# A change to a kernel

A Trainium2 kernel in raw Bass. Each change is traced through the code before it is run; then its result is given, and at the end why.

## The inputs

From the reference program:

~~~python
D_MODEL = 1024
BATCH = 1
SEQ = 512
DEPTH = 1
POOL_WIDTH = D_MODEL // 2
POOL_WINDOWS = (2, 4, 8, 16)
N_POOL_GROUPS = len(POOL_WINDOWS)
POOL_GROUP = POOL_WIDTH // N_POOL_GROUPS
N_HEADS = 8
HEAD_DIM = 64
ATTN_WIDTH = N_HEADS * HEAD_DIM
MOBA_BLOCK = 256
MOBA_TOPK = 3
Q_CHUNK = 32
D_FF = 4 * D_MODEL
N_BRANCHES = 2
IN_WIDTH = POOL_WIDTH + 3 * ATTN_WIDTH + N_BRANCHES * D_MODEL
EPS = 1e-6
NEG = -1e30
DEPTH_2 = 2
N_MIXERS = 2
N_DIFF_LAYERS = (DEPTH_2 + 1) // 2
N_SWA_LAYERS = DEPTH_2 // 2
DIFF_HEADS = 8
DIFF_HEAD_DIM = D_MODEL // DIFF_HEADS // 2
DIFF_Q_BLOCK = 128
SWA_Q_HEADS = 16
SWA_KV_HEADS = 4
SWA_GROUP = SWA_Q_HEADS // SWA_KV_HEADS
SWA_HEAD_DIM = D_MODEL // SWA_Q_HEADS
WINDOW = 128
SWA_BLOCK = WINDOW
ROPE_DIM = 64
ROPE_THETA = 10000.0
D_FF_2 = 2816
CONV_WIDTH = 3
PLE_DIM = 256
_drawn_inputs = setup_inputs
def setup_inputs(seed=0):
    out = dict(first_inputs(seed))
    for name, value in second_inputs(seed + 1).items():
        if name != "x":
            out[name + "_2"] = value
    return out
def setup_inputs(seed=0):
    import zlib
    import numpy as np
    out = dict(_drawn_inputs(seed))
    spreads = {}
    factors = {'norm_mix_pre': 3.202,
     'b_gate': 25.634,
     'pool_scale': 11.615,
     'norm_mix_post': 11.205,
     'norm_mlp_pre': 17.527,
     'norm_mlp_post': 13.638,
     'ple_norm_2': 52.101,
     'diff_lambda_2': 5.525,
     'diff_subln_2': 9.155,
     'swa_sinks_2': 29.904,
     'ffn_conv_b_2': 14.106,
     'attn_norm_2': 2.691,
     'ffn_norm_2': 5.331}
    for name, (base, spread) in spreads.items():
        noise = np.random.default_rng([zlib.crc32(name.encode()), seed]).standard_normal(out[name].shape)
        drawn = base * np.exp(spread * noise) if base else spread * noise
        out[name] = __import__('jax').numpy.asarray(drawn.astype(out[name].dtype))
    for name, factor in factors.items():
        out[name] = (out[name] * factor).astype(out[name].dtype)
    return out
~~~

## The kernel

This version passes the check below. Parts that the changes do not touch are left out, as marked.

~~~python
from contextlib import ExitStack
import numpy as np
import concourse.bass as bass
from concourse import mybir
F = mybir.dt.float32
R = mybir.dt.float32r
I32 = mybir.dt.int32
ACT = mybir.ActivationFunctionType
ALU = mybir.AluOpType
AX = mybir.AxisListType.X
S = 512
NC = 8
# ... lines 13 to 36 left out
    def mark(self, key, by=1):
        self.n += by
        self.at[key] = self.n
        return self.sem, by
# ... lines 41 to 43 left out
    def wait_ge(self, signal, key):
        value = 0 if isinstance(self.e, Count) else signal.at[key]
        if self.seen.get(signal.name, 0) < value:
            self.seen[signal.name] = value
            self.e.wait_ge(signal.sem, value)
class Count:
    def wait_ge(self, *a, **k):
        return self
# ... lines 52 to 54 left out
class Pool:
    def __init__(self, views):
        self.views, self.free = dict(enumerate(views)), [(i, ()) for i in range(len(views))]
    def get(self):
        assert self.free, "no buffer is free"
        i, events = self.free.pop(0)
        return i, self.views[i], tuple(events)
    def release(self, i, *events):
        self.free.append((i, events))
# ... lines 64 to 70 left out
        self.free = [x for x in self.free if x[0] < first]
# ... lines 72 to 74 left out
        return tuple(t for _, ts in gone for t in ts)
# ... lines 76 to 92 left out
class Machine:
    def __init__(self, nc, ctx):
        def sb(name, shape, dt):
            return ctx.enter_context(nc.sbuf_tensor(name, shape, dt))
# ... lines 97 to 101 left out
        self.ssq = sb("ssq", [128, S], F)
        self.rb = sb("rb", [128, S], F)
# ... lines 104 to 106 left out
        self.ones = sb("ones", [128, 2], F)
        self.vec = sb("vec", [128, NV], F)
        self.sm = sb("sm", [128, 96], F)
# ... lines 110 to 113 left out
        self.banks = [ctx.enter_context(nc.psum_tensor(f"b{i}", [128, S], F)) for i in range(8)]
# ... lines 115 to 122 left out
    def vc(self, name, i):
        return self.vec[:, V_COLS[name] + i:V_COLS[name] + i + 1]
STB = 7
# ... lines 126 to 153 left out
def gpsimd_program(e, m, table):
    w = Lane(e)
    w_high, w_low, low, els = (m.sig(k) for k in ("w_high", "w_low_p", "low_p", "elem_p"))
    for n, (kind, a) in enumerate(table):
        if kind == "constants":
            e.memset(m.ident[:, :], 0.0).then_inc(*els.mark((n, 0)))
            e.memset(m.ones[:, :], 1.0).then_inc(*els.mark((n, 1)))
            w.wait_ge(els, (n, 0))
            e.affine_select(out=m.ident[:, :], in_=m.ident[:, :], compare_op=ALU.not_equal, fill=1.0, base=0,
                            pattern=[[-1, 128]], channel_multiplier=1).then_inc(*els.mark(n))
# ... lines 164 to 172 left out
        elif kind == "sum_square" and a[3] == "p":
# ... lines 174 to 176 left out
            e.tensor_tensor(m.ssq[:, :], m.ssq[:, :], q, ALU.add).then_inc(*els.mark(n))
        elif kind == "rope" and a[6] == "p":
# ... lines 179 to 181 left out
            e.tensor_tensor(sh, sh, sr, ALU.mult).then_inc(*els.mark((n, 0)))
            w.wait_ge(m.sig("rope_v"), (n, 1))
            w.wait_ge(els, (n, 0))
            e.tensor_tensor(t1, t1, sh, ALU.add).then_inc(*els.mark(n))
        elif kind == "silu":
            z, y, conv = a
            w.wait_ge(m.sig("act"), n)
            e.tensor_tensor(y, y, z, ALU.mult).then_inc(*els.mark(n))
        elif kind == "normalize" and a[2] == "p":
            p, su, _, inverse = a
            w.wait_ge(*inverse)
            e.tensor_scalar(p, p, su, 1.0, ALU.mult, ALU.mult).then_inc(*els.mark(n))
def scalar_program(e, m, table):
    w = Lane(e)
    w_high, high, square, act, soft = (m.sig(k) for k in ("w_high", "high", "square", "act", "soft_a"))
    for n, (kind, a) in enumerate(table):
        if kind == "warm":
            w.wait_ge(*a[0])
            e.activation(m.sm[:, 94:95], m.ones[:, 0:1], ACT.Copy).then_inc(*act.mark(n))
# ... lines 201 to 206 left out
        elif kind == "round":
            dst, src, made, free, scale = a
            for t in made + free:
                w.wait_ge(*t)
            if scale != 1.0:
                e.activation(src, src, ACT.Copy, scale=scale).then_inc(*high.mark((n, 0)))
                w.wait_ge(high, (n, 0))
            e.activation(dst, src, ACT.Copy).then_inc(*high.mark(n))
        elif kind == "input_high":
            uh, src, g, made, free = a
            for t in made + free:
                w.wait_ge(*t)
            e.activation(uh, src, ACT.Copy, scale=g).then_inc(*high.mark(n))
        elif kind == "square_first":
            src, made, sum_free = a
            for t in made + sum_free:
                w.wait_ge(*t)
            e.activation(m.ssq[:, :], src, ACT.Square).then_inc(*square.mark(n))
        elif kind == "copy_rb":
# ... lines 226 to 229 left out
            e.activation(m.rb[:, :], m.banks[STB][:, :], ACT.Copy).then_inc(*act.mark(n))
# ... lines 231 to 245 left out
        elif kind == "turn_high":
# ... lines 247 to 250 left out
            e.activation(dst, src, ACT.Copy).then_inc(*high.mark(n))
        elif kind == "out_high":
            oh, src, pv_done = a
            w.wait_ge(*pv_done)
            e.activation(oh, src, ACT.Copy).then_inc(*high.mark(n))
        elif kind == "sigmoid":
            z, bias, made = a
            w.wait_ge(*made)
            if bias is None:
                e.activation(z, z, ACT.Sigmoid).then_inc(*act.mark(n))
# ... lines 261 to 268 stand in the diff
        elif kind == "square_relu":
            z, made = a
            w.wait_ge(*made)
            e.activation(z, z, ACT.Square).then_inc(*act.mark(n))
        elif kind == "lambda":
            z, landed = a
            w.wait_ge(m.sig("stat_v"), (n, 1))
            e.activation(z[:, 386:388], z[:, 384:386], ACT.Exp).then_inc(*act.mark(n))
        elif kind == "square_of":
# ... lines 278 to 281 left out
            e.activation(q, z, ACT.Square).then_inc(*square.mark(n))
# ... lines 283 to 292 left out
def tensor_program(e, m, table):
    w = Lane(e)
    mm, score, turned, pv, stat = (m.sig(k) for k in ("mm", "score", "turned", "pv", "stat_t"))
    for n, (kind, a) in enumerate(table):
        if kind == "mm":
# ... lines 298 to 304 left out
            for j, (b, c) in enumerate(places):
                ps = m.banks[b][:, :]
                e.matmul(ps, wh[:, c:c + 128], xh, start=start, stop=False)
                e.matmul(ps, wh[:, c:c + 128], xl, start=False, stop=False)
                last = e.matmul(ps, wl[:, c:c + 128], xh, start=False, stop=stop)
                if stop or j == len(places) - 1:
                    last.then_inc(*mm.mark((n, j)))
# ... lines 312 to 314 left out
        elif kind == "score":
# ... lines 316 to 318 left out
            ps = m.banks[b][:, c0:c0 + nk]
# ... lines 320 to 322 left out
            e.matmul(ps, qh[rr, qs], kl[rr, ks], start=False, stop=True).then_inc(*score.mark(n))
        elif kind == "turn":
            b, src, blocks, free, made = a
# ... lines 326 to 330 left out
        elif kind == "pv":
# ... lines 332 to 335 left out
            for k, (_, kt, lo, hi) in enumerate(parts):
                vs = slice(128 * kt, 128 * kt + 128)
                ph, pl = (pt[z][:, kt, lo:hi] for z in range(2))
                dst = m.banks[b][:, 256 * pr + lo:256 * pr + hi]
                e.matmul(dst, vh[:, vs], ph, start=first, stop=False, skip_group_check=True)
                e.matmul(dst, vh[:, vs], pl, start=False, stop=False, skip_group_check=True)
                x = e.matmul(dst, vl[:, vs], ph, start=False, stop=k == len(parts) - 1, skip_group_check=True)
# ... lines 343 to 354 stand in the diff
            w.wait_ge(*rooted)
            for t in free:
                w.wait_ge(*t)
            for q in range(4):
                x = e.matmul(m.banks[STB][:, 128 * q:128 * q + 128],
                             m.sm[:, col + q:col + q + 1].to_broadcast([128, 128]), m.ident[:, :],
                             start=True, stop=True)
            x.then_inc(*stat.mark(n))
        elif kind == "pool_mm":
# ... lines 364 to 366 left out
            ps = m.banks[b][:, :]
            e.matmul(ps, pwh[:, cs], gh, start=True, stop=False)
            e.matmul(ps, pwh[:, cs], gl, start=False, stop=False)
            e.matmul(ps, pwl[:, cs], gh, start=False, stop=True).then_inc(*mm.mark((n, 0)))
def vector_program(e, m, table):
    w = Lane(e)
    evac, low, soft, els, stat, rope = (m.sig(k) for k in ("evac", "low_v", "soft_v", "elem_v", "stat_v", "rope_v"))
    banks = m.banks
    for n, (kind, a) in enumerate(table):
# ... lines 376 to 382 left out
        elif kind == "input_low":
# ... lines 384 to 386 left out
                w.wait_ge(*t)
            e.scalar_tensor_tensor(out=ul, in0=src, scalar=g, in1=uh.bitcast(F), op0=ALU.mult,
                                   op1=ALU.subtract).then_inc(*low.mark(n))
        elif kind == "sum_square" and a[3] == "v":
            q, squared, sum_ready = a[:3]
            w.wait_ge(*squared)
# ... lines 393 to 399 stand in the diff
                w.wait_ge(*t)
            if eps is None:
                e.tensor_scalar(x, banks[STB][:, 0:4], 1.0 / D, EPS, ALU.mult, ALU.add).then_inc(*stat.mark((n, 0)))
            else:
                w.wait_ge(*eps[1])
                e.scalar_tensor_tensor(out=x, in0=banks[STB][:, 0:4], scalar=1.0 / D, in1=eps[0], op0=ALU.mult,
                                       op1=ALU.add).then_inc(*stat.mark((n, 0)))
            w.wait_ge(stat, (n, 0))
            e.tensor_scalar(m.smi[:, :], x.bitcast(I32), 1, None, ALU.arith_shift_right).then_inc(*stat.mark((n, 1)))
            w.wait_ge(stat, (n, 1))
            e.tensor_scalar(y.bitcast(I32), m.smi[:, :], -1.0, float(0x5F3759DF), ALU.mult,
                            ALU.add).then_inc(*stat.mark((n, 2)))
            k = 2
            for _ in range(3):
                w.wait_ge(stat, (n, k))
                e.tensor_tensor(s, y, y, ALU.mult).then_inc(*stat.mark((n, k + 1)))
                w.wait_ge(stat, (n, k + 1))
                e.scalar_tensor_tensor(out=s, in0=s, scalar=-0.5, in1=x, op0=ALU.mult,
                                       op1=ALU.mult).then_inc(*stat.mark((n, k + 2)))
                w.wait_ge(stat, (n, k + 2))
                e.scalar_tensor_tensor(out=y, in0=s, scalar=1.5, in1=y, op0=ALU.add,
                                       op1=ALU.mult).then_inc(*stat.mark((n, k + 3)))
# ... lines 422 to 455 left out
        elif kind == "sine":
            dst, r, reduced, which = a
            if which:
                w.wait_ge(m.sig("act"), n)
                e.tensor_scalar(dst, dst, m.vc("sgn", 0), None, ALU.mult).then_inc(*rope.mark(n))
        elif kind == "row_max":
# ... lines 462 to 465 left out
            e.reduce_max(nm, banks[b][:, :], AX, negate=True).then_inc(*soft.mark(n))
# ... lines 467 to 474 left out
        elif kind == "combine":
            pa, pb, ratio, scaled = a
            w.wait_ge(*scaled)
            e.scalar_tensor_tensor(out=pa, in0=pb, scalar=ratio, in1=pa, op0=ALU.mult,
                                   op1=ALU.add).then_inc(*soft.mark(n))
        elif kind == "eps_sums":
            dst, sums, summed = a
# ... lines 482 to 485 left out
        elif kind == "mask_min":
# ... lines 487 to 490 left out
            e.tensor_tensor_reduce(p, src, mk, -sl, BIG, ALU.add, ALU.min, nm).then_inc(*soft.mark(n))
# ... lines 492 to 495 left out
        elif kind == "sink_column":
# ... lines 497 to 499 left out
            e.tensor_copy(banks[b][:, 384:385], m.sink8[:, t:t + 1]).then_inc(*soft.mark(n))
# ... lines 501 to 509 left out
        elif kind == "scaled_out":
            z, b, rb, free, mm_done = a
            w.wait_ge(*mm_done)
            w.wait_ge(*rb)
            for t in free:
                w.wait_ge(*t)
            e.tensor_tensor(z, banks[b][:, :], m.rb[:, :], ALU.mult).then_inc(*evac.mark(n))
        elif kind == "scaled_q":
            z, b, gain, rb, free, mm_done = a
            w.wait_ge(*mm_done)
            w.wait_ge(*rb)
            for t in free:
                w.wait_ge(*t)
            e.scalar_tensor_tensor(out=z, in0=banks[b][:, :], scalar=gain, in1=m.rb[:, :], op0=ALU.mult,
                                   op1=ALU.mult).then_inc(*evac.mark(n))
        elif kind == "rope":
            sh, t1, b, mm_done, cr, sr, eng, f1, f2, folded = a
            w.wait_ge(*mm_done)
            for t in f1:
                w.wait_ge(*t)
            e.stream_shuffle(sh, banks[b][:, :], SWAP).then_inc(*rope.mark((n, 0)))
# ... lines 531 to 533 left out
            e.tensor_tensor(t1, banks[b][:, :], cr, ALU.mult).then_inc(*rope.mark((n, 1)))
            if eng == "v":
# ... lines 536 to 538 left out
                e.tensor_tensor(t1, t1, sh, ALU.add).then_inc(*rope.mark(n))
        elif kind == "double":
            dst, src, width, made, free = a
            for t in free:
                w.wait_ge(*t)
            w.wait_ge(*made)
            e.tensor_tensor(dst[:, width:S], src[:, width:S], src[:, 0:S - width], ALU.add).then_inc(*els.mark((n, 0)))
            e.tensor_copy(dst[:, 0:width], src[:, 0:width]).then_inc(*els.mark(n))
        elif kind == "mean":
            dst, src, x, g, made = a
            c = V_COLS["icnt"] + 16 * g
            w.wait_ge(*made)
            e.tensor_tensor(dst[:, 0:16], src[:, 0:16], m.vec[:, c:c + 16], ALU.mult).then_inc(*els.mark((n, 0)))
            w.wait_ge(els, (n, 0))
            e.tensor_tensor(dst[:, 0:16], dst[:, 0:16], x[:, 0:16], ALU.subtract).then_inc(*els.mark((n, 1)))
            e.scalar_tensor_tensor(out=dst[:, 16:S], in0=src[:, 16:S], scalar=1.0 / (2 << g), in1=x[:, 16:S],
                                   op0=ALU.mult, op1=ALU.subtract).then_inc(*els.mark(n))
        elif kind == "pool_scale":
            z, b, g, mm_done, free = a
            w.wait_ge(*mm_done)
            for t in free:
                w.wait_ge(*t)
            e.tensor_scalar(z, banks[b][:, :], m.vc("pool_scale", g), None, ALU.mult).then_inc(*evac.mark(n))
        elif kind == "gated":
            z, b, mm_done, gate_done = a
            w.wait_ge(*mm_done)
            w.wait_ge(*gate_done)
            e.tensor_tensor(z, banks[b][:, :], z, ALU.mult).then_inc(*evac.mark(n))
        elif kind == "merge":
            z, z0, made, made0 = a
            w.wait_ge(*made)
# ... lines 570 to 591 stand in the diff
            w.wait_ge(*mm_done)
            w.wait_ge(*before)
            e.tensor_tensor(dst, banks[b][:, :], dst, ALU.add).then_inc(*evac.mark(n))
        elif kind == "lambda":
            z, landed = a
            w.wait_ge(*landed)
            L = z[:, 0:256].rearrange("p (a b c) -> p a b c", a=2, b=2)
            e.tensor_tensor(z[:, 256:384].rearrange("p (a c) -> p a c", a=2), L[:, :, 0, :], L[:, :, 1, :],
                            ALU.mult).then_inc(*stat.mark((n, 0)))
            w.wait_ge(stat, (n, 0))
            e.reduce_sum(z[:, 384:386], z[:, 256:384].rearrange("p (a b) -> p a b", b=64),
                         AX).then_inc(*stat.mark((n, 1)))
            w.wait_ge(m.sig("act"), n)
            e.tensor_tensor(m.lam, z[:, 387:388], z[:, 386:387], ALU.subtract).then_inc(*stat.mark((n, 2)))
            w.wait_ge(stat, (n, 2))
            e.tensor_scalar(m.lam, m.lam, -0.2, None, ALU.add).then_inc(*stat.mark((n, 3)))
            s = V_COLS["sinks"]
            e.tensor_scalar(m.sink8, m.vec[:, s:s + 16], 8.0, None, ALU.mult).then_inc(*stat.mark((n, 4)))
            e.tensor_scalar(m.subg, m.vc("subln", 0), 0.8, None, ALU.mult).then_inc(*stat.mark(n))
        elif kind == "fold_rope":
            rb, made = a
            w.wait_ge(*rb)
            for t in made:
                w.wait_ge(*t)
            e.tensor_tensor(m.cr, m.rope[:, 0, :], m.rb[:, :], ALU.mult).then_inc(*rope.mark((n, 0)))
            e.tensor_tensor(m.sr, m.rope[:, 1, :], m.rb[:, :], ALU.mult).then_inc(*rope.mark(n))
        elif kind == "residual":
            hk, src, y_done, h_done = a
# ... lines 620 to 623 left out
            e.tensor_tensor(hk, src, hk, ALU.add).then_inc(*evac.mark(n))
        elif kind == "out_copy":
# ... lines 626 to 629 left out
            e.tensor_copy(z, banks[b][:, :]).then_inc(*evac.mark(n))
        elif kind == "out_scale":
            z, spread_done, copied = a
            w.wait_ge(*spread_done)
            w.wait_ge(*copied)
            e.scalar_tensor_tensor(out=z, in0=z, scalar=m.subg, in1=banks[STB][:, :], op0=ALU.mult,
                                   op1=ALU.mult).then_inc(*els.mark(n))
        elif kind == "conv_two":
            y, z, left, right, one, times = a
            w.wait_ge(*one)
            e.scalar_tensor_tensor(out=y[:, 1:S], in0=z[:, 0:S - 1], scalar=left, in1=y[:, 1:S], op0=ALU.mult,
                                   op1=ALU.add).then_inc(*els.mark((n, 0)))
            w.wait_ge(els, (n, 0))
            e.scalar_tensor_tensor(out=y[:, 0:S - 1], in0=z[:, 1:S], scalar=right, in1=y[:, 0:S - 1], op0=ALU.mult,
                                   op1=ALU.add).then_inc(*els.mark((n, 1)))
            if times is not None:
                gate, gated = times
                w.wait_ge(els, (n, 1))
                w.wait_ge(*gated)
                e.tensor_tensor(y, y, gate, ALU.mult).then_inc(*els.mark(n))
            else:
                els.at[n] = els.n
        elif kind == "times":
            z, y, made, copied = a
            w.wait_ge(*made)
            w.wait_ge(*copied)
            e.tensor_tensor(z, z, y, ALU.mult).then_inc(*els.mark(n))
        elif kind == "final":
# ... lines 658 to 661 left out
            e.scalar_tensor_tensor(out=m.h[:, k, :], in0=m.h[:, k, :], scalar=m.vc("final", k),
                                   in1=banks[STB][:, :], op0=ALU.mult, op1=ALU.mult).then_inc(*els.mark(n))
# ... lines 664 to 697 left out
class Schedule:
    def __init__(self, m, A, out, units):
        self.m, self.plan, self.units, self.rows = m, units, [], []
        self.last = {}
# ... lines 702 to 704 left out
    def row(self, kind, *args):
        self.rows.append((kind, args))
        self.begun.append(self.time_of(args))
        return len(self.rows) - 1
# ... lines 709 to 717 left out
    def done(self, engine, name, key):
        n = key[0] if isinstance(key, tuple) else key
        kind, args = self.rows[n]
        start = max(self.clock[engine], self.begun[n] + 0.06)
        took = duration(kind, engine, args)
        self.begun[n] = self.ended[(name, key)] = start + took
        self.clock[engine] = start + max(0.06, took - (0.0 if engine in ("pe", "gp") else 0.09))
        self.last[engine] = (self.m.sig(name), key)
        return self.last[engine]
    def now(self, engine):
        return (self.last[engine],) if engine in self.last else ()
class Flow:
    def __init__(self, sc):
        self.sc, self.products, self.waiting = sc, None, []
    def add(self, process):
# ... lines 733 to 738 left out
    def run(self, products):
        self.products = products
        sc, more = self.sc, True
        while self.waiting or more:
# ... lines 743 to 747 left out
            now = sc.clock["pe"]
# ... lines 749 to 757 left out
            if more:
                step = next(self.products, "end")
                if step == "end":
                    more = False
                    continue
                if step != "idle" or len(self.waiting) != before:
# ... lines 764 to 766 left out
def build(sc, m, A, out):
    h, fa, sm, banks, vec, hl, vc = m.h, m.fa, m.sm, m.banks, m.vec, m.hl, m.vc
    row, done, now, plan = sc.row, sc.done, sc.now, sc.plan
# ... lines 770 to 775 left out
    bank_free = [()] * 8
# ... lines 777 to 810 left out
    launch = flow.add
    def rot(l):
        b = l.pop(0)
        l.append(b)
        return b
# ... lines 816 to 823 left out
    def multiply(unit, places, x, freed, start, stop, evac=None):
        u, parts, split_done = unit
# ... lines 826 to 831 left out
    def linear(name, G, K, rhs, ntiles, evac, lb, first=0):
        kk = 4 // G
        base = first * K // 4
        for g in range(ntiles // G):
            got = banks_of(lb, G)
            while got is None:
                yield "idle"
                got = banks_of(lb, G)
            bs, freed = got
            for ku in range(K // kk):
                unit = next_unit(name, base + g * (K // kk) + ku)
                for q in range(kk):
                    k = ku * kk + q
                    while rhs(k) is None:
                        yield "idle"
                    places = tuple((b, (q * G + j) * 128) for j, b in enumerate(bs))
                    multiply(unit, places, rhs(k), freed, k == 0, k == K - 1,
                             lambda j, b, t: evac(first + g * G + j, b, t))
                    freed = ()
                    yield
    def linear_pairs(name, rhs, ntiles, evac, lb):
        for j in range(ntiles):
            if j % 2 == 0:
                unit = next_unit(name, j // 2)
            got = banks_of(lb, 1)
            while got is None:
                yield "idle"
                got = banks_of(lb, 1)
            (b,), freed = got
            for k in range(2):
                while rhs(k) is None:
                    yield "idle"
                multiply(unit, ((b, (2 * k + j % 2) * 128),), rhs(k), freed, k == 0, k == 1,
                         lambda _, b, t: evac(j, b, t))
                freed = ()
                yield
    T = Pool([m.tmp[:, i, :] for i in range(NT)])
    T.lend([m.gbuf[:, i, :] for i in range(4)])
    def take_back(first):
# ... lines 871 to 879 left out
        return tuple(t for _, ts in gone for t in ts)
    def parts_of(dst, src, made, eng, free, tell, scale=1.0):
        dh, dl = dst
        yield 0, "ac", lambda: (*made, *free())
        hi = done("ac", "high", row("round", dh, src, tuple(made), tuple(free()), scale))
        yield 0, eng, lambda: (hi,)
# ... lines 886 to 893 stand in the diff
        return stat["cols"][col][0]
    def spread(col, rooted):
# ... lines 896 to 914 stand in the diff
        x["sum"] = done("ve", "elem_v", n) if eng == "v" else done("gp", "elem_p", n)
        T.release(i, x["sum"])
# ... lines 917 to 929 stand in the diff
        bank_free[STB] = (x["rb"],)
    def scaled(x, b, tok, need=3):
        yield 0, "v", lambda: (tok, x["rb"]) if x["rb"] and len(T.free) >= need else None
        i, z, free = T.get()
        v = done("ve", "evac", row("scaled_out", z, b, x["rb"], free, tok))
        bank_free[b] = stat["rb_use"] = (v,)
# ... lines 936 to 943 left out
    h_tok = [(load(h[:, 0, :], A["x"][:, 0, :], after=0.0),)]
# ... lines 945 to 957 left out
    def make_u(x, k, gain, free):
        uh, ul = x["slots"][k]
# ... lines 960 to 965 left out
    def input_of(x, k, gain, free):
        launch(make_u(x, k, (gain[0], gain[1] + k), free))
        launch(square(x, h[:, k, :], h_tok[k][0]))
    t_rope = []
    def rope_table(which, shift, add):
# ... lines 971 to 973 left out
        before = (*f1, *f2, *f3)
# ... lines 975 to 982 left out
            v = done("ve", "rope_v", n)
        for i in (i0, i1, i2, i3):
            T.release(i, v)
        t_rope.append(v)
    LB2 = [0, 1]
    LB7 = [0, 1, 2, 3, 4, 5, 6]
# ... lines 989 to 1001 stand in the diff
        while not ready(6):
            yield "idle"
        yield from linear_pairs(name + "d", lambda k: part(6 + k) if ready(6 + k) else None, 8, evac,
                                [0, 1, 2, 3, 4, 5, 6, STB])
    heads_used, scored = set(), set()
    def heads(n, VT, span, O, PTb, P_of, p_done, rank0, per):
# ... lines 1008 to 1011 left out
        def lows(t, i, b, nb, k0, turned):
# ... lines 1013 to 1017 left out
            hi = done("ac", "high", row("turn_high", dst[0], src, turned, free))
# ... lines 1019 to 1022 left out
        def turns_of(t):
            for i in range(4):
# ... lines 1025 to 1029 left out
                lo, hi = span(i)
# ... lines 1031 to 1038 left out
        def products_of(t):
            for pr in range(2):
# ... lines 1041 to 1048 left out
                ready = (*vt, small[(t, 2 * pr)], small[(t, 2 * pr + 1)])
# ... lines 1050 to 1052 left out
                parts = []
# ... lines 1054 to 1065 left out
    def attention_pairs(npairs, Q, KT, VT, span, c0, sinks, mask_of, slope, O, PTb, norm_on):
# ... lines 1067 to 1070 left out
        def soft(t, i, b, score):
            x = tile[(t, i)]
            wide, nb, nm, su = x["wide"], x["nb"], x["nm"], x["su"]
            mk, made = mask_of(t, i)
# ... lines 1075 to 1091 left out
        def scores(p):
            for i in range(4):
# ... lines 1094 to 1100 left out
                lo, hi = span(i)
# ... lines 1102 to 1127 left out
    def attention_diff(n, Q, KT, VT, span, O, PTb):
# ... lines 1129 to 1132 left out
        def soft(t, i, bs, score):
            x = tile[(t, i)]
            a, pb, su, k = x["p"], x["pb"], x["su"], x["k"]
            parts = []
# ... lines 1137 to 1154 left out
        def scores(t):
            for i in range(4):
# ... lines 1157 to 1163 left out
                lo, hi = span(i)
# ... lines 1165 to 1190 left out
    def v_tile(x, dst, key, gate):
        def process(b, tok):
# ... lines 1193 to 1200 left out
            hi = done("ac", "high", row("turn_high", vh, banks[tb][:, :], t, ()))
# ... lines 1202 to 1210 left out
    def rope_tile(dst, key, scale=1.0, gate=always, free=lambda: now("pe"), eng="p", low="p"):
# ... lines 1212 to 1226 left out
    def O1(t, pv_done):
        j, r = t // 2, 64 * (t % 2)
        oh, ol = (z[r:r + 64, :] for z in hl(OO + j))
        src = banks[obk][r:r + 64, :]
        yield 0, "ac", lambda: (pv_done,)
        hi = done("ac", "high", row("out_high", oh, src, pv_done))
        yield 0, "ve", lambda: (hi,)
        lo = done("ve", "low_v", row("out_low", ol, oh, src, hi))
        bank_free[obk] = (lo,)
        o_tok[j] = o_tok.get(j, ()) + (lo,)
    def y_chunk(j):
        return fa[:, j, :]
    y_tok = {}
# ... lines 1240 to 1247 left out
        i, z, free = T.get()
# ... lines 1249 to 1252 left out
    def first_block():
# ... lines 1254 to 1383 left out
        while 7 not in heads_used:
            yield "idle"
        t_heads = now("pe")
        for jj in range(4):
            if jj:
                yield from linear("w_gp", 2, 8, rhs_u, 2, evac_g(0), LB7, first=2 * jj)
                yield from linear("w_ga", 2, 8, rhs_u, 2, evac_g(8), LB7, first=2 * jj)
            if jj == 3:
                t_u_free = now("pe")
# ... lines 1393 to 1432 stand in the diff
                        T.release(i, y)
                        a_tok[(blk, q)] = (y,)
                    yield from parts_of(hl(a_slot(blk, q)), z, (s,), "v", lambda: a_free[blk - 2], tell)
                launch(process())
            return f
        def evac_acc(first, last, yn):
# ... lines 1439 to 1449 left out
        yn3 = None
        for blk in range(NB + 1):
            if blk in (2, 4):
                launch(rope_table(blk // 2 - 1, (0.25, 0.0)[blk // 2 - 1], (float(np.pi / 2), 0.0)[blk // 2 - 1]))
            if blk == 6:
                launch(small_consts())
# ... lines 1456 to 1462 stand in the diff
                a_free[blk - 1] = now("pe")
        return u3
    def residual_to(nxt, u, free):
        def f(j, b, tok):
            v = done("ve", "evac", row("residual", h[:, j, :], banks[b][:, :], (tok,), h_tok[j]))
            h_tok[j] = bank_free[b] = (v,)
            input_of(u, j, nxt, free)
        return f
# ... lines 1471 to 1474 left out
    def second_block_diff(u):
# ... lines 1476 to 1480 left out
        def O2(t, pv_done):
            yield 0, "ve", lambda: (pv_done,) if T.free else None
            i, z, f1 = T.get()
            z_t = done("ve", "evac", row("out_copy", z, obk, pv_done, f1))
            bank_free[obk] = (z_t,)
            yield 0, "ac", lambda: (z_t,) if T.free else None
            j, q, f2 = T.get()
            sq = done("ac", "square", row("square_of", q, z, z_t, f2))
            c = 56 + 4 * (t % 2)
# ... lines 1490 to 1496 stand in the diff
            yield 0, "ve", lambda: (x,)
            w = done("ve", "elem_v", row("out_scale", z, x, z_t))
            bank_free[STB] = (w,)
            def tell(y):
                T.release(i, y)
                o_tok2[t] = (y,)
# ... lines 1503 to 1513 left out
        for t in range(1, 8):
            gate = lambda t=t: t < 2 or t - 2 in scored
            vgate = lambda t=t: t < 2 or t - 2 in heads_used
            base = QK + (t % 2) * 2
            for name, ev in (("d_q", rope_tile(base, ("q2", t), 0.125, gate)), ("d_k", rope_tile(base + 1, ("k2", t), 1.0, gate)),
                             ("d_v", v_tile(u, VV + t % 2, ("v2", t), vgate)))[1 if t == 1 else 0:]:
                yield from linear(name, 1, 8, rhs_u, 1, ev, lb, first=t - (2 if name == "d_q" else 1))
                if lb[-1] == 6:
# ... lines 1522 to 1528 stand in the diff
        gv = {}
        first_lent = len(T.views)
        T.lend([cr, sr], *now("ve"), *now("gp"))
        pts = {}
        def inputs_p(k):
            yield 0, "ac", lambda: () if 3 in a_free and len(T.free) > 4 else None
            i, z, free = T.get()
# ... lines 1536 to 1544 left out
        def evac_conv(b, val):
            def f(j, bk, tok):
                q = j - 4 * b
                ch = j + (FF2 if val else 0)
                left, mid, right = (vc("cw", (l * 3 + z) * 2 * FF2 + ch) for z in range(3))
# ... lines 1550 to 1581 left out
        def up(b):
            G, off = (4, 4 * b) if b < 5 else (2, 20)
            sfx, fst = ("", 4 * b) if b < 5 else ("t", 0)
            for val in (False, True):
                ev = evac_conv(b, val)
                yield from linear(f"f_{'gv'[val]}{l}{sfx}", G, 8, rhs_u, G, lambda j, bk, t: ev(j - fst + off, bk, t),
                                  LB7, first=fst)
# ... lines 1589 to 1593 left out
        def down_last(u_free):
            def evac(j, bk, tok):
# ... lines 1596 to 1624 left out
                yield from down(b - 1)
        yield from up(5)
        u_free = now("pe")
        yield from down(3)
        yield from down_last(u_free)
        pl = {}
        def evac_pp(j, b, tok):
# ... lines 1632 to 1638 stand in the diff
                i, z, v = yield from scaled(pn, b, tok, 2)
                yield 0, "ac", lambda: (v,)
                s = done("ac", "act", row("sigmoid", z, None, v))
                yield 0, "v", lambda: (s, pl[j])
                v = done("ve", "elem_v", row("times", z, y_chunk(j), s, pl[j]))
                v = done("ve", "evac", row("residual", h[:, j, :], z, (v,), h_tok[j]))
                T.release(i, v)
# ... lines 1646 to 1657 left out
    def second_block_sliding(u, crsr_free):
# ... lines 1659 to 1692 left out
        yield from linear("s_first", 4, 8, rhs_u, 4, lambda j, b, t: evac_first[j](0, b, t), [0, 1, 2, 3])
        lb = [6, 0, 1]
        for j in range(8):
            gate = lambda j=j: j < 2 or j - 2 in scored
            yield from linear("s_q", 1, 8, rhs_u, 1, rope_tile(QK + j % 2, ("q3", j), 1.0, gate), lb, first=j)
            if lb[-1] == 6:
# ... lines 1699 to 1705 stand in the diff
        def process():
            yield 0, "v", lambda: (x["spread"],) if x["spread"] else None
            for k in range(NC):
                v = done("ve", "elem_v", row("final", k, x["spread"], h_tok[k]))
                if k % 2:
                    n = row("store", out[:, k - 1:k + 1, :], h[:, k - 1:k + 1, :], v, stored)
# ... lines 1712 to 1720 left out
    flow.run(whole())
    assert plan is None or st["used"] == total
def lay(w, G):
    K, N = w.shape
    kk = 4 // G
    u = w.reshape(K // 128 // kk, kk, 128, N // (128 * G), 128 * G).transpose(3, 0, 2, 1, 4).reshape(-1, 2, 128, 512)
# ... lines 1727 to 1735 stand in the diff
SWA_ORDER = [4 * (2 * (j // 4) + r) + j % 4 for j in range(8) for r in range(2)]
def columns(v):
    v = v.reshape(-1, v.shape[-1])
    return np.concatenate([r.reshape(-1, 128).T for r in v], axis=1)
def shape_constants():
    inv = (np.float32(10000.0) ** (-np.arange(0, 64, 2, dtype=np.float32) / np.float32(64))).astype(np.float32)
# ... lines 1742 to 1755 left out
def layout(i):
# ... lines 1757 to 1780 left out
    a["w_down"] = lay_blocks(i["w_down"][0], 512, 1)
    w = i["diff_w_qkv_2"][0]
    a["d_q"], a["d_k"], a["d_v"] = (lay(half_interleave(w[:, :1024]), 1), lay(half_interleave(w[:, 1024:2048]), 1),
                                    lay(w[:, 2048:], 1))
    wq, wk = half_interleave(w[:, :256]), half_interleave(w[:, 1024:1152])
    a["d_first"] = lay(np.concatenate([w[:, 2048:2176], wq[:, :128], wk, wq[:, 128:]], axis=1), 4)
# ... lines 1787 to 1799 stand in the diff
        a[f"f_v{l}"], a[f"f_v{l}t"] = lay(w[:, 2816:5376], 4), lay(w[:, 5376:], 2)
        w = i["ffn_w_down_2"][l]
        a[f"f_d{l}"], a[f"f_d{l}t"] = lay_blocks(w[:2560], 512, 1), lay(w[2560:], 2)
        a[f"p_p{l}"] = lay(i["ple_w_proj_2"][l], 4)
        w = i["ple_w_gate_2"][l]
        a[f"p_g{l}4"], a[f"p_g{l}1"] = lay(w[:, :512], 4), lay(w[:, 512:], 1)
# ... lines 1806 to 1818 left out
~~~

## The check

Each version is built for the chip and then run in the instruction-level simulator with its race detector on. The run must end, and the outputs must be finite and agree with the reference within bounds. A version can fail by a data race, a semaphore race, a deadlock, NaN or inf, wrong values, a read of memory that it has not written, or a refusal by the build. The simulator fills memory that was never written with NaN and refuses most reads of bytes that still belong to an earlier tile.

## Change 1, to the kernel above

~~~diff
--- before.py
+++ after.py
@@ -261,8 +261,8 @@
             else:
                 e.activation(z, z, ACT.Sigmoid, bias=bias).then_inc(*act.mark(n))
         elif kind == "copy_out":
-            dst, b, mm_done, free = a
-            w.wait_ge(*mm_done)
+            dst, b, made, free = a
+            w.wait_ge(*made)
             for t in free:
                 w.wait_ge(*t)
             e.activation(dst, m.banks[b][:, :], ACT.Copy).then_inc(*act.mark(n))
@@ -343,12 +343,14 @@
                 first = False
             x.then_inc(*pv.mark(n))
         elif kind == "columns":
-            src, made, free = a[0], a[1], a[2]
-            for t in free + made:
-                w.wait_ge(*t)
-            for i in range(4):
-                x = e.matmul(m.banks[STB][:, i:i + 1], src[:, 128 * i:128 * i + 128], m.ones[:, 0:1],
-                             start=True, stop=True)
+            parts, free = a[0], a[1]
+            for t in free:
+                w.wait_ge(*t)
+            for k, (src, made) in enumerate(parts):
+                w.wait_ge(*made)
+                for i in range(4):
+                    x = e.matmul(m.banks[STB][:, i:i + 1], src[:, 128 * i:128 * i + 128], m.ones[:, 0:1],
+                                 start=k == 0, stop=k == len(parts) - 1, skip_group_check=True)
             x.then_inc(*stat.mark(n))
         elif kind == "spread":
             col, rooted, free = a
@@ -393,7 +395,7 @@
             w.wait_ge(*sum_ready)
             e.tensor_tensor(m.ssq[:, :], m.ssq[:, :], q, ALU.add).then_inc(*els.mark(n))
         elif kind == "columns":
-            D, col, sm_free, eps = a[3], a[4], a[5], a[6]
+            D, col, sm_free, eps = a[2], a[3], a[4], a[5]
             x, y, s = m.sm[:, col + 4:col + 8], m.sm[:, col:col + 4], m.sm[:, col + 8:col + 12]
             w.wait_ge(m.sig("stat_t"), n)
             for t in sm_free:
@@ -570,22 +572,23 @@
             w.wait_ge(*made0)
             e.tensor_tensor(z, z, z0, ALU.add).then_inc(*els.mark(n))
         elif kind == "residual_norm":
-            z, y, hk, gain, rb, y_done, free = a
+            b, y, hk, gain, rb, y_done, free = a
+            ps = banks[b][:, :]
             w.wait_ge(*rb)
             w.wait_ge(*y_done)
             for t in free:
                 w.wait_ge(*t)
-            e.tensor_tensor(z, y, m.rb[:, :], ALU.mult).then_inc(*els.mark((n, 0)))
+            e.tensor_tensor(ps, y, banks[STB][:, :], ALU.mult).then_inc(*els.mark((n, 0)))
             w.wait_ge(els, (n, 0))
-            e.scalar_tensor_tensor(out=hk, in0=z, scalar=gain, in1=hk, op0=ALU.mult,
+            e.scalar_tensor_tensor(out=ps, in0=ps, scalar=gain, in1=hk, op0=ALU.mult,
                                    op1=ALU.add).then_inc(*els.mark(n))
         elif kind == "relu":
-            z, b, rb, free, mm_done = a
-            w.wait_ge(*mm_done)
+            z, src, rb, free, made = a
+            w.wait_ge(*made)
             w.wait_ge(*rb)
             for t in free:
                 w.wait_ge(*t)
-            e.scalar_tensor_tensor(out=z, in0=banks[b][:, :], scalar=0.0, in1=m.rb[:, :], op0=ALU.max,
+            e.scalar_tensor_tensor(out=z, in0=src, scalar=0.0, in1=m.rb[:, :], op0=ALU.max,
                                    op1=ALU.mult).then_inc(*evac.mark(n))
         elif kind == "accumulate":
             dst, b, mm_done, before = a
@@ -886,8 +889,8 @@
         n = row("rest", dl, dh, src, hi, eng)
         tell(done("ve", "low_v", n) if eng == "v" else done("gp", "low_p", n))
     stat = dict(sum_free=(), rb_use=(), cols={})
-    def rstd_cols(src, made, D, col, eps=None):
-        n = row("columns", src, tuple(made), bank_free[STB], D, col, stat["cols"].get(col, ()), eps)
+    def rstd_cols(parts, D, col, eps=None):
+        n = row("columns", tuple(parts), bank_free[STB], D, col, stat["cols"].get(col, ()), eps)
         done("pe", "stat_t", n)
         bank_free[STB] = ((m.sig("stat_v"), (n, 0)),)
         stat["cols"][col] = (done("ve", "stat_v", n),)
@@ -896,19 +899,26 @@
         n = row("spread", col, rooted, bank_free[STB])
         bank_free[STB] = None
         return done("pe", "stat_t", n)
-    def norm(slots, sums=None, rank=-3):
-        return dict(slots=slots, tok=[None] * NC, n=0, sum=None, rb=None, spread=None, last=False, sums=sums, rank=rank)
+    def norm(slots, sums=None, rank=-3, keep=False, two=False):
+        return dict(slots=slots, tok=[None] * NC, n=0, sum=None, rb=None, spread=None, last=False, sums=sums, rank=rank, keep=keep, two=two)
     def rhs_of(x):
         return lambda k: (*x["slots"][k], x["tok"][k]) if x["tok"][k] else None
-    def square(x, src, made):
+    def square(x, src, made, then=None):
         yield 0, "ac", lambda: (made,) if x["n"] == 0 or (x["sum"] and T.free) else None
         x["n"] += 1
         if x["n"] == 1:
             x["sum"] = done("ac", "square", row("square_first", src, (made,), stat["sum_free"]))
             x["left"] = NC - 1
+            if then:
+                then(x["sum"])
             return
         i, q, free = T.get()
         s = done("ac", "square", row("square_of", q, src, made, free))
+        if then:
+            then(s)
+        if x["left"] == 1 and x["two"]:
+            launch(root(x, (i, q, s)))
+            return
         yield 0, "v", lambda: (s, x["sum"])
         eng = "v" if x["left"] == 1 else x["sums"] or ("p" if sc.clock["gp"] + 0.5 < sc.clock["ve"] else "v")
         n = row("sum_square", q, s, x["sum"], eng)
@@ -917,13 +927,19 @@
         x["left"] -= 1
         if x["left"] == 0:
             launch(root(x))
-    def root(x):
-        yield x["rank"], "pe", lambda: None if bank_free[STB] is None else (x["sum"], *bank_free[STB])
-        v = rstd_cols(m.ssq, (x["sum"],), 1024.0, 0)
+    def root(x, more=None):
+        made = (x["sum"], more[2]) if more else (x["sum"],)
+        yield x["rank"], "pe", lambda: None if bank_free[STB] is None else (*made, *bank_free[STB])
+        v = rstd_cols(((m.ssq, x["sum"]), *([more[1:]] if more else [])), 1024.0, 0)
         stat["sum_free"] = now("pe")
+        if more:
+            T.release(more[0], *now("pe"))
         yield x["rank"], "pe", lambda: None if bank_free[STB] is None else (v, *bank_free[STB])
         x["spread"] = t = spread(0, v)
         if x["last"]:
+            return
+        if x["keep"]:
+            x["rb"] = t
             return
         yield 0, "ac", lambda: (t, *stat["rb_use"])
         x["rb"] = done("ac", "act", row("copy_rb", t, stat["rb_use"]))
@@ -989,13 +1005,18 @@
     sbk = [2, 3]
     tbk = [4, 5]
     obk = 6
-    def outputs(name, part, ready, scores_done, evac):
+    def outputs(name, part, ready, scores_done, evac, early):
         def add(j, b, tok):
             h_tok[j] = bank_free[b] = (done("ve", "evac", row("residual", h[:, j, :], banks[b][:, :], (tok,), h_tok[j])),)
-        for z, stage in enumerate("ab"):
-            while not ready(2 * z + 1):
+        if early:
+            for z, stage in enumerate("ab"):
+                while not ready(2 * z + 1):
+                    yield "idle"
+                yield from linear_pairs(name + stage, lambda k: part(2 * z + k), 8, add, LB2)
+        else:
+            while not ready(3):
                 yield "idle"
-            yield from linear_pairs(name + stage, lambda k: part(2 * z + k), 8, add, LB2)
+            yield from linear(name + "a", 1, 4, part, 8, add, LB2)
         while not ready(5) or not scores_done():
             yield "idle"
         yield from linear_pairs(name + "c", lambda k: part(4 + k), 8, add, [0, 1, 2, 3])
@@ -1393,40 +1414,64 @@
             yield from linear("w_bp", 2, 4, rhs_p, 2, evac_bp, LB7, first=2 * jj)
             yield from linear("w_ba", 2, 4, rhs_o1, 2, evac_ba, LB7, first=2 * jj)
         rhs_m = lambda k: (*hl(MM[k]), m_tok[k]) if k in m_tok else None
-        def post_norm(gain, nxt, u_free):
-            yn = norm(None)
+        def post_norm(gain, nxt, u_free, spare):
+            yn = norm(None, rank=-2, keep=True, two=True)
             u = norm(U_A, rank=-2 if nxt[0] == "attn" else -3)
+            def parts(k, b, made):
+                uh, ul = u["slots"][k]
+                ps, g = banks[b][:, :], vc(nxt[0], nxt[1] + k)
+                yield 0, "ac", lambda: (made,)
+                hi = done("ac", "high", row("input_high", uh, ps, g, (made,), u_free))
+                h_tok[k] = (done("ac", "act", row("copy_out", h[:, k, :], b, made, ())),)
+                launch(square(u, h[:, k, :], h_tok[k][0]))
+                yield 0, "v", lambda: (hi,)
+                n = row("input_low", (uh, ul), ps, g, hi, (made,), u_free)
+                u["tok"][k] = (done("ve", "low_v", n),)
+                bank_free[b] = (u["tok"][k][0], h_tok[k][0])
             def residual(k):
-                yield 0, "v", lambda: (yn["rb"], y_tok[k]) if yn["rb"] and len(T.free) > 2 and (
-                    k < 2 or u["tok"][k - 2]) else None
-                i, z, free = T.get()
-                v = done("ve", "elem_v", row("residual_norm", z, y_chunk(k), h[:, k, :], vc(gain, k), yn["rb"], y_tok[k],
-                                             free))
-                T.release(i, v)
-                h_tok[k] = stat["rb_use"] = (v,)
-                input_of(u, k, nxt, u_free)
+                yield 0, "v", lambda: (yn["rb"], y_tok[k], *bank_free[spare[0]]) if yn["rb"] and (
+                    bank_free[spare[0]] is not None) and (k < 2 or u["tok"][k - 2]) else None
+                b = rot(spare)
+                v = done("ve", "elem_v", row("residual_norm", b, y_chunk(k), h[:, k, :], vc(gain, k), yn["rb"],
+                                             y_tok[k], bank_free[b]))
+                bank_free[b] = None
+                launch(parts(k, b, v))
                 if k + 1 < NC:
                     launch(residual(k + 1))
+                else:
+                    bank_free[STB] = (v,)
             launch(residual(0))
             return yn, u
         def evac_y(yn):
             def f(j, b, tok):
-                y_tok[j] = done("ac", "act", row("copy_out", y_chunk(j), b, tok, t_heads))
-                bank_free[b] = (y_tok[j],)
-                launch(square(yn, y_chunk(j), y_tok[j]))
+                def copied(s):
+                    y_tok[j] = done("ac", "act", row("copy_out", y_chunk(j), b, tok, t_heads))
+                    bank_free[b] = (y_tok[j],)
+                launch(square(yn, banks[b][:, :], tok, copied))
             return f
-        yn, u2 = post_norm("mix_post", ("mlp_pre", 0), t_u_free)
+        spare = []
+        yn, u2 = post_norm("mix_post", ("mlp_pre", 0), t_u_free, spare)
         yield from linear("w_out4", 4, 8, rhs_m, 4, evac_y(yn), LB7)
         yield from linear("w_out1", 1, 8, rhs_m, 4, lambda j, b, t: evac_y(yn)(4 + j, b, t), LB7)
+        spare += LB7[4:]
         rhs_u2 = rhs_of(u2)
         def evac_up(blk):
             def f(j, b, tok):
                 q = j - 4 * blk
                 def process():
-                    yield 0, "v", lambda: (tok, u2["rb"]) if u2["rb"] and len(T.free) > 1 else None
-                    i, z, free = T.get()
-                    v = done("ve", "evac", row("relu", z, b, u2["rb"], free, tok))
-                    bank_free[b] = stat["rb_use"] = (v,)
+                    if blk == 0:
+                        yield 0, "ac", lambda: (tok,) if len(T.free) > 1 else None
+                        i, z, free = T.get()
+                        c = done("ac", "act", row("copy_out", z, b, tok, free))
+                        bank_free[b] = (c,)
+                        yield 0, "v", lambda: (c, u2["rb"]) if u2["rb"] else None
+                        v = done("ve", "evac", row("relu", z, z, u2["rb"], (), c))
+                        stat["rb_use"] = (v,)
+                    else:
+                        yield 0, "v", lambda: (tok, u2["rb"]) if u2["rb"] and len(T.free) > 1 else None
+                        i, z, free = T.get()
+                        v = done("ve", "evac", row("relu", z, banks[b][:, :], u2["rb"], free, tok))
+                        bank_free[b] = stat["rb_use"] = (v,)
                     yield 0, "ac", lambda: (v,)
                     s = done("ac", "act", row("square_relu", z, v))
                     def tell(y):
@@ -1456,7 +1501,7 @@
             if blk < NB:
                 yield from linear("w_up", 4, 8, rhs_u2, 4, evac_up(blk), LB7, first=4 * blk)
             if blk == NB:
-                yn3, u3 = post_norm("mlp_post", ("attn", 0), now("pe"))
+                yn3, u3 = post_norm("mlp_post", ("attn", 0), now("pe"), [4, 5, 6])
             if blk >= 1:
                 yield from linear("w_down", 1, 4, rhs_a(blk - 1), 8, lambda j, bk, t, b=blk: evac_acc(b == 1, b == NB, yn3)(
                     j - 8 * (b - 1), bk, t), LB7, first=8 * (blk - 1))
@@ -1490,7 +1535,7 @@
             eps = done("ve", "soft_v", row("eps_sums", sm[:, 64:68], sm[:, c:c + 4], sum1_tok[t]))
             sum1_free[t % 2] = (eps,)
             yield 0, "pe", lambda: None if bank_free[STB] is None else (sq, *bank_free[STB])
-            v = rstd_cols(q, (sq,), 128.0, 12, (sm[:, 64:68], eps))
+            v = rstd_cols(((q, sq),), 128.0, 12, (sm[:, 64:68], eps))
             T.release(j, *now("pe"))
             yield 0, "pe", lambda: None if bank_free[STB] is None else (v, *bank_free[STB])
             x = spread(12, v)
@@ -1522,7 +1567,7 @@
                     lb = LB2
         nxt = norm(U_A)
         yield from outputs("d_o", lambda k: (*hl(OO + k), o_tok2[k]), lambda k: k in o_tok2, lambda: 7 in scored,
-                           residual_to(("ffn", 0), nxt, now("pe")))
+                           residual_to(("ffn", 0), nxt, now("pe")), False)
         return nxt
     def ffn2(l, u, slots, nxt_gain):
         rhs_u = rhs_of(u)
@@ -1632,7 +1677,7 @@
             pl[j] = done("ac", "act", row("copy_out", y_chunk(j), b, tok, heads_end))
             bank_free[b] = (pl[j],)
         nx = norm(slots, rank=-2)
-        nx["last"] = nxt_gain is None
+        nx["last"] = nx["two"] = nxt_gain is None
         ub_free = now("pe")
         def evac_pg(j, b, tok):
             def process():
@@ -1699,7 +1744,7 @@
                 lb = LB2
         nxt = norm(U_B)
         yield from outputs("s_o", lambda k: (*hl(OO + k), o_tok[k]), lambda k: len(o_tok.get(k, ())) == 2,
-                           lambda: 7 in scored, residual_to(("ffn", 8), nxt, now("pe")))
+                           lambda: 7 in scored, residual_to(("ffn", 8), nxt, now("pe")), True)
         return nxt
     def last_norm(x):
         stored = m.sig("stored")
@@ -1727,9 +1772,12 @@
     return np.ascontiguousarray(u.transpose(0, 2, 1, 3)).reshape(-1, 128, 1024)
 def lay_blocks(w, n, G):
     return np.concatenate([lay(w[i:i + n], G) for i in range(0, w.shape[0], n)])
-def lay_outputs(a, name, w):
+def lay_outputs(a, name, w, early):
     for z, stage in enumerate("abcd"):
         a[name + stage] = lay(w[256 * z:256 * z + 256], 2)
+    if not early:
+        a[name + "a"] = lay(w[:512], 1)
+        del a[name + "b"]
 def half_interleave(w):
     K, N = w.shape
     return w.reshape(K, N // 64, 2, 2, 16).transpose(0, 1, 3, 2, 4).reshape(K, N)
@@ -1787,13 +1835,13 @@
     for n, t in (("d_q", 2), ("d_k", 1), ("d_v", 1)):
         a[n] = np.ascontiguousarray(a[n][t:])
     w = i["diff_w_o_2"][0]
-    lay_outputs(a, "d_o", w)
+    lay_outputs(a, "d_o", w, False)
     w = i["swa_w_qkv_2"][0]
     wq = w[:, :1024].reshape(1024, 16, 64)[:, so].reshape(1024, 1024)
     a["s_q"] = lay(half_interleave(wq), 1)
     a["s_first"] = lay(np.concatenate([w[:, 1280:], half_interleave(w[:, 1024:1280])], axis=1), 4)
     w = i["swa_w_o_2"][0].reshape(16, 64, 1024)[so].reshape(1024, 1024)
-    lay_outputs(a, "s_o", w)
+    lay_outputs(a, "s_o", w, True)
     for l in range(2):
         w = i["ffn_w_up_2"][l]
         a[f"f_g{l}"], a[f"f_g{l}t"] = lay(w[:, :2560], 4), lay(w[:, 2560:2816], 2)
~~~

### Trace

1. The diff in order.
 - `copy_out`: `mm_done` renamed `made`; same wait, same bank read.
 - PE `columns`: takes a list `parts`; for each part k, four matmuls go into columns 0..3 of `m.banks[STB]`, `start=k == 0`, `stop` on the last part. The vector side's indices shift by one.
 - `residual_norm`: works in a PSUM bank b instead of a T slot, reads `banks[STB]`, leaves `hk` alone. `relu`: source is an operand.
 - `rstd_cols`, `norm` (`keep`, `two`), `square` (`then`), `root` (`more`).
 - `outputs`, `lay_outputs`: `early` flag; for `d_o`, stages a and b merge into one K=512 product.
 - `post_norm`: list `spare`, process `parts`. `evac_y`: squares from the bank, then copies out.
 - `evac_up`: block 0 copies out before `rb`.
 - Call sites: `rstd_cols(((q, sq),), ...)`, `nx["two"]`, and the `False`/`True` flags.

2. `columns` argument indices. `row("columns", tuple(parts), bank_free[STB], D, col, cols, eps)` gives a[0]=parts, a[1]=free, a[2]=D, a[3]=col, a[4]=sm_free, a[5]=eps. PE reads a[0], a[1]; the vector reads `a[2], a[3], a[4], a[5]`. They agree, and the attention call passes one (src, token) pair.

3. Legality of `residual_norm`. The first instruction has SBUF `y`, PSUM `banks[STB]`, output fp32 PSUM. The second has PSUM `ps`, SBUF `hk`, a [P,1] gain, output PSUM. The Trainium skill's page on PSUM allows one PSUM tensor input per VectorE instruction and 4-byte writes, so both are legal. The in-place second step waits `(n, 0)`.

4. STB lifetime under `keep`. `spread` sets `bank_free[STB] = None`; `root` sets `x["rb"] = t` and returns. Residuals k=0..7 read STB after waiting on `rb`, the spread's token. At k=7 the else branch sets `bank_free[STB] = (v,)`. All earlier residuals precede v on the vector queue, so the next PE write to STB waits for the last reader. `u`'s own root waits while STB is None. Closed.

5. The `spare` banks. `residual` waits `*bank_free[spare[0]]`, sets the bank to None, and `parts` returns it with `(u["tok"][k][0], h_tok[k][0])`: the low read and the ACT copy. The next writer waits for both. `input_high` precedes the copy on ACT, and `input_low` waits `hi`.
 Could ACT's `copy_out` and DVE's `input_low` be reading bank b together? `input_low` waits on `hi` and `made`, not on the copy's token. Nothing orders the two reads. No byte is raced, since both are reads, but the PSUM page says two engines on one bank and quadrant collide, reads included. This is a possible overlap, dependent on timing: the copy is issued right behind `input_high`, and `input_low` starts when `input_high` is done. It remains open as a lesser candidate.

6. `h`: the new value reaches `h[:, k, :]` by `copy_out` after `residual_norm` has read `hk` (made = v). The square of `h` waits `h_tok[k][0]`. Closed.

7. `evac_y`: `square` reads the bank on `tok`, then `then(s)` issues `copy_out` with `tok`, on the same ACT engine; `bank_free[b]` becomes the copy's token, which follows the square in ACT's FIFO. `then` is called on the first path too, so `y_tok` is set for every j. Closed.

8. `early=False`: `linear(name + "a", 1, 4, part, 8, ...)` has kk=4, one unit per output tile, 8 units. `lay(w[:512], 1)` gives 512/128/4=1 unit for each of 1024/128=8 tiles: 8. Stage c still covers k 4,5 and d covers 6,7. Closed.

9. `evac_up` block 0: the copy goes bank to T slot, and the relu later runs in place on z after c and `rb`. Releasing the bank early lets the up products go on. No cycle appears in the printed lines; the number of T slots is in left-out lines.

10. Now `square` with `two`. `left` starts at 7. Each `sum_square` takes one off. When the eighth square is issued after six sums, `left == 1` and `launch(root(x, (i, q, s)))`. If the eighth square were issued earlier, with `left == 2`, it would go the old way and `left` would reach 0. Is the new path taken? The last `w_out1` tile needs 8 k-steps of three matmuls each after the previous one, so the sixth sum normally precedes it. `square` also demands `x["sum"]` before issuing. So the new path is the ordinary case. `root` then passes two parts: `(m.ssq, x["sum"])` and `(q, s)`. Both are waited on by PE; q is released with PE's token. Ordering is fine.

11. The values of the two-part `columns`, by hand. The trips are k=0: i=0,1,2,3 with `start=True`; k=1: i=0,1,2,3 with `start=False`. All eight outputs are [128, 1] in the one bank STB, all four quadrants. The question is whether the k=0 bits survive until k=1.
 By the PSUM page, a first matmul clears the written bits of the whole 2 KiB bank on the quadrants written, then sets its own columns.
 - k=0, i=0: column 0 = A0, bits {0}.
 - i=1: clears all, column 1 = A1, bits {1}.
 - i=2: bits {2}.
 - i=3: bits {3}; data A0..A3 all still there.
 - k=1, i=0: bit 0 clear, so column 0 is overwritten with B0. i=1: overwritten with B1. i=2: overwritten with B2. i=3: bit 3 set, column 3 = A3+B3.
 A is the sum over seven chunks, B over the one chunk in q. Thus tokens 0..383 keep one chunk of eight. `skip_group_check=True` removes a check and leaves the bits as they are.

12. Size of the effect. The vector side multiplies by 1/1024 and takes the inverse root, so rstd is about sqrt(8)=2.8 times too large for 384 of 512 tokens. `post_norm` sets `two=True` for both post-norms, and `nx["two"] = nxt_gain is None` sets it for the final norm, which scales the stored output directly. Nothing later normalises the output again. B is a sum of squares, positive, plus EPS, so the values stay finite.

13. A one-part use (such as attention): four start=True matmuls, nothing accumulates later, data stays. Correct, which sets it apart from the two-part case.

14. Weighing. The overwrite of columns 0..2 occurs wherever the two-part root runs, on any timing of the engines, and in the last norm reaches the output directly. The read-read meeting of step 5 is only possible. Everything else closed. The forecast is finite outputs, off by a factor near 2.8 on three quarters of the tokens.

Verdict before the run: it gives wrong values (chance of passing: 4 in 100).

### Result

The version failed with a data race.

~~~text
PsumBankConflict: PSUM bank conflict (core 0): DVE READ(b2) and the earlier Activation READ(b2) both use PSUM bank 2, partitions 0-31, and nothing orders them: the earlier instruction is Activation instruction #254 and engine DVE is only synchronized with Activation instructions through #253.
Prior Instruction I-3299 : ACT Activation out=[dt.float32@h_set:[[4096, 128], [1, 512]]] in=[dt.float32@b2_set:[[512, 128], [1, 512]], 0, 1, 0] func=ActivationFunctionType.Copy  update:S[act]++1
Current Instruction I-17818 : DVE TensorScalarPtr wait:S[high]>=78 out=[dt.float32r@ra_set+512:[[32768, 128], [1, 512]]] in=[dt.float32@b2_set:[[512, 128], [1, 512]], dt.float32@vec_set+36:[[547, 128], [1, 1]], dt.float32@ra_set:[[32768, 128], [1, 512]]] op0=AluOpType.mult reverse0=False op1=AluOpType.subtract reverse1=False apply_transpose=False is_tensor_scalar_addr=False is_scalar_tensor_tensor=True is_tensor_tensor_scan=False negate_second_output=False  update:S[low_v]++1
~~~

## Trying a fix

Step 5 describes this fault: the DVE read of b2 by `input_low` waits only for S[high]>=78, so Activation #254, the `copy_out` read, is unordered. The copy's token must join `input_low`. Step 11's separate bit-clearing fault in `columns` is mended with it.

~~~diff
--- before.py
+++ after.py
@@ -351,5 +351,5 @@
                 for i in range(4):
                     x = e.matmul(m.banks[STB][:, i:i + 1], src[:, 128 * i:128 * i + 128], m.ones[:, 0:1],
-                                 start=k == 0, stop=k == len(parts) - 1, skip_group_check=True)
+                                 start=k == 0 and i == 0, stop=k == len(parts) - 1, skip_group_check=True)
             x.then_inc(*stat.mark(n))
         elif kind == "spread":
@@ -1425,6 +1425,6 @@
                 h_tok[k] = (done("ac", "act", row("copy_out", h[:, k, :], b, made, ())),)
                 launch(square(u, h[:, k, :], h_tok[k][0]))
-                yield 0, "v", lambda: (hi,)
-                n = row("input_low", (uh, ul), ps, g, hi, (made,), u_free)
+                yield 0, "v", lambda: (hi, h_tok[k][0])
+                n = row("input_low", (uh, ul), ps, g, hi, (made, h_tok[k][0]), u_free)
                 u["tok"][k] = (done("ve", "low_v", n),)
                 bank_free[b] = (u["tok"][k][0], h_tok[k][0])
~~~

The low part now reads the bank only after the ACT copy has completed, at both post-norms. The copy waits only for `residual_norm` and stands right behind `input_high` on ACT, for which `input_low` waits already, so the new wait adds no cycle. In `columns` one start clears the bits, columns 1 to 3 then overwrite on clear bits, and the second part adds in all four. The later low part moves the planned order, and left-out lines may still hide a bank conflict or a missing free buffer, but a pass is likely. Chance of passing: 85 in 100.

The patched version passed the check.

In the run the detector reported no unordered pair in the patched version, and the values were right; it was not run on a chip. Waiting on `h_tok[k][0]` cures the fault and gives up the overlap of a chunk's low part with its own copy. The loop by which `input_low` waits on every token of `made` stands partly in left-out lines. As `post_norm` serves both norms, no second place is left to mend. The `start=k == 0 and i == 0` hunk was not tested alone, so the run does not prove that it was needed.

## Why change 1 failed

The deciding rule stands in the message and in the Trainium skill's page on PSUM: two engines may not use one bank and quadrant at once, reads against reads included. Where they overlap on a chip, the page measures error 1004 and mostly wrong data. Before the change `residual_norm` updated `hk` in SBUF, so it left no PSUM bank for both engines to read.

The trace in hindsight. Step 5 found the exact pair, quoted the rule and left it "a lesser candidate"; step 14 ranked it below step 11 as "only possible". That assumed that the reads must meet in time. The race detector asks whether anything orders them, and it stops the run at the pair, while values are compared only at the end.

The fault of step 11 follows from the page's written-bit rule, but no result shows it: `residual` waits on `yn["rb"]`, so the root of `yn` came before the pair, and the run stopped before any comparison. The patched version clears the bits once and passes, yet both hunks were run together.

Step 10 gives `x["sum"]` as a reason for the order of the last square. It is set from the first square on, so that condition does not show that the sixth `sum_square`, which adds the seventh square, was issued.

To carry over. When a change moves a shared operand into a PSUM bank, list every engine that touches the bank and check that each pair of accesses by two engines to one quadrant of it, two reads included, is ordered by a wait that covers the earlier access itself and not only one before it. An unordered pair is a failure for a race detector even where the overlap depends on timing.
